# A change to a kernel

A Trainium2 kernel in Tile. Each change is traced through the code before it is run; then its result is given, and at the end why.

## The inputs

From the reference program:

~~~python
D_MODEL = 1024
BATCH = 1
SEQ = 512
DEPTH = 1
CHUNK = 64
Q_BLOCK = 128
EPS = 1e-6
D_MIX = D_MODEL
M_HEADS = 4
M_WIDTH = D_MIX // 2
M_HEAD_DIM = M_WIDTH // M_HEADS
CONV_WIDTH = 4
A_HEADS = 4
A_WIDTH = D_MIX - M_WIDTH
A_HEAD_DIM = A_WIDTH // A_HEADS
A_QK_DIM = A_HEAD_DIM // 2
IN_SIZES = (2 * M_WIDTH, M_WIDTH, M_WIDTH, M_HEADS, M_HEADS, A_WIDTH, A_WIDTH, A_WIDTH)
IN_COLS = sum(IN_SIZES)
IN_SPLITS = tuple(int(s) for s in np.cumsum(IN_SIZES)[:-1])
N_GROUPS = 4
EXPERTS_PER_GROUP = 8
N_EXPERTS = N_GROUPS * EXPERTS_PER_GROUP
TOP_K = 2
D_EXPERT = D_MODEL // 2
MOE_BLOCK = 256
PLE_DIM = 256
MIX_WIDTH = D_MODEL
POOL_WIDTH = MIX_WIDTH // 2
POOL_WINDOWS = (2, 4, 8, 16)
N_POOL_GROUPS = len(POOL_WINDOWS)
POOL_GROUP = POOL_WIDTH // N_POOL_GROUPS
HEAD_DIM = 64
ATTN_WIDTH = MIX_WIDTH - POOL_WIDTH
N_Q_HEADS = ATTN_WIDTH // HEAD_DIM
N_KV_HEADS = 2
GQA_GROUP = N_Q_HEADS // N_KV_HEADS
KV_WIDTH = N_KV_HEADS * HEAD_DIM
WINDOW = 128
BLOCK = 128
def setup_inputs(seed=0):
    out = dict(first_inputs(seed))
    for name, value in second_inputs(seed + 1).items():
        if name != "x":
            out[name + "_2"] = value
    return out
def setup_inputs(seed=0):
    import zlib
    import numpy as np
    out = dict(_drawn_inputs(seed))
    spreads = {}
    factors = {'norm1_w': 2.843,
     'b_igate': 64.0,
     'conv_b': 4.494,
     'm_norm_w': 3.349,
     'q_norm_w': 5.755,
     'k_norm_w': 4.75,
     'lambda_q1': 5.272,
     'a_norm_w': 3.881,
     'norm2_w': 3.847,
     'b_group': 6.177,
     'b_expert': 4.472,
     'attn_sinks_2': 200.0,
     'ln1_b_2': 2.889,
     'ln2_b_2': 3.154,
     'b_ple_gate_2': 8.0}
    for name, (base, spread) in spreads.items():
        noise = np.random.default_rng([zlib.crc32(name.encode()), seed]).standard_normal(out[name].shape)
        drawn = base * np.exp(spread * noise) if base else spread * noise
        out[name] = __import__('jax').numpy.asarray(drawn.astype(out[name].dtype))
    for name, factor in factors.items():
        out[name] = (out[name] * factor).astype(out[name].dtype)
    return out
~~~

## The kernel

This version passes the check below. Parts that the changes do not touch are left out, as marked.

~~~python
import math
from contextlib import ExitStack
import concourse.bass as bass
import concourse.tile as tile
from concourse import mybir
from concourse._compat import with_exitstack
F32 = mybir.dt.float32
F32R = mybir.dt.float32r
I32 = mybir.dt.int32
U32 = mybir.dt.uint32
AF = mybir.ActivationFunctionType
ALU = mybir.AluOpType
AX = mybir.AxisListType
PSUM = bass.MemoryType.PSUM
S, D = 512, 1024
NT = 4
EPS = 1e-6
BIG = 1e30
WB = 2112
LAMBDA_INIT = 0.8 - 0.6 * math.exp(0.0)
@with_exitstack
def hybrid_moe_block(ctx: ExitStack, tc: tile.TileContext, A, out):
    nc = tc.nc
    V, P, T, G = nc.vector, nc.scalar, nc.tensor, nc.gpsimd
    def bcast(ap, n, offset=0):
        return bass.AP(tensor=ap.tensor, offset=ap.offset + offset, ap=[[0, 128], [1, n]])
    const = ctx.enter_context(tc.tile_pool(name="const", bufs=1))
    small = ctx.enter_context(tc.tile_pool(name="small", bufs=4))
    big = ctx.enter_context(tc.tile_pool(name="big", bufs=3))
    psp = ctx.enter_context(tc.tile_pool(name="psp", bufs=2, space=PSUM))
    slots = ctx.enter_context(tc.tile_pool(name="slots", bufs=1, side="right"))
    NSLOT = 11
    RO = (10, 0, 1, 2, 4, 3, 5, 6, 7, 8, 9)
    def slot(i, dt=F32):
        return slots.tile([128, WB], dt, name=f"slot{i}", tag=f"s{i}")
    cur = {"raw": (0, 1), "hi": (2, 3), "lo": (4, 5), "n": 0}
    NPS = {"mm": 3, "sc": 2, "pt": 2, "po": 1}
    def bank(tag, shape=(128, 512)):
        return psp.tile(list(shape), F32, name=f"ps_{tag}", tag=tag, bufs=NPS[tag])
    def big_tile(shape, dt, name):
        return big.tile(shape, dt, name=name, tag="b16", bufs=3)
    def wload(parts, nk, n):
        raw = slot(cur["raw"][cur["n"] % 2])
        rv = raw[:, :nk * n].rearrange("p (k n) -> p k n", k=nk)
        o = 0
        for src, c, *ks in parts:
            if ks:
                nc.sync.dma_start(rv[:, ks[0]:ks[1]], src)
            else:
                nc.sync.dma_start(rv[:, :, o:o + c], src)
                o += c
        return rv
    def wsplit(rv, nk, n):
        hi = slot(cur["hi"][cur["n"] % 2], F32R)
        lo = slot(cur["lo"][cur["n"] % 2], F32R)
        cur["n"] += 1
        hv = hi[:, :nk * n].rearrange("p (k n) -> p k n", k=nk)
        lv = lo[:, :nk * n].rearrange("p (k n) -> p k n", k=nk)
        for h in range(2):
            s = slice(nk // 2 * h, nk // 2 * (h + 1))
            P.activation(hv[:, s], rv[:, s], AF.Copy)
            V.tensor_tensor(lv[:, s], rv[:, s], hv.bitcast(F32)[:, s], op=ALU.subtract)
        return hv, lv
    def wblock(parts, nk=8, n=256):
        return wsplit(wload(parts, nk, n), nk, n)
    def mm3(ps, lh, ll, rh, rl, first=True, last=True):
        seq = list(zip(lh, rh)) + list(zip(lh, rl)) + list(zip(ll, rh))
        for i, (a, b) in enumerate(seq):
            T.matmul(ps, a, b, start=first and i == 0, stop=last and i == len(seq) - 1)
    def rsqrt(dst, xh, n):
        t = small.tile([128, n], I32, name=f"rsi{n}")
        V.tensor_scalar(t, xh.bitcast(I32), 1, None, op0=ALU.logical_shift_right)
        y = small.tile([128, n], F32, name=f"rsy{n}")
        V.tensor_scalar(y.bitcast(I32), t, -1.0, 1593268703.0, op0=ALU.mult, op1=ALU.add)
        a = small.tile([128, n], F32, name=f"rsa{n}")
# ... lines 76 to 82 left out
    def run_all(*gens):
        gens = [iter(g) for g in gens]
        while gens:
            gens = [g for g in gens if next(g, StopIteration) is not StopIteration]
# ... lines 87 to 89 left out
    pA = es1.enter_context(tc.tile_pool(name="pA", bufs=1))
    esx = ExitStack()
    px = esx.enter_context(tc.tile_pool(name="px", bufs=2))
    xts = []
    n1row = px.tile([128, D], F32, name="n1row", bufs=1)
    for t in range(NT):
        xt = px.tile([128, D], F32, name="xt", bufs=4)
# ... lines 97 to 100 left out
    def wi(c0, n):
        return [(w_in[:, :, c0:c0 + n], n)]
    C_MV, C_MO, C_G, C_AQ, C_AK, C_AV = 1024, 1536, 2048, 2056, 2568, 3080
    jp = const.tile([128, 128], I32)
    G.iota(jp, pattern=[[1, 128]], base=0, channel_multiplier=-1)
    ident = const.tile([128, 128], F32)
    V.tensor_scalar(ident, jp, 0.0, None, op0=ALU.is_equal)
# ... lines 108 to 111 left out
    def half_ms(ss, n, eps):
        ms = small.tile([128, 1], F32, name="ms")
        V.tensor_scalar(ms, ss, 0.5 / n, 0.5 * eps, op0=ALU.mult, op1=ALU.add)
        return ms
    def turn(src, t, dh, dl, nch=8, c0=0):
        for j in range(0, nch, 4):
            pt = bank("pt", (128, 4, 128))
            for c in range(4):
                T.transpose(pt[:, c], src[:, (j + c) * 128:(j + c + 1) * 128], ident)
            ts = slice(t * 128, (t + 1) * 128)
            P.activation(dh[:, c0 + j:c0 + j + 4, ts], pt, AF.Copy)
            V.tensor_tensor(dl[:, c0 + j:c0 + j + 4, ts], pt, dh.bitcast(F32)[:, c0 + j:c0 + j + 4, ts], op=ALU.subtract)
    for t in range(NT):
        xn = px.tile([128, D], F32, name="xn")
        ss = small.tile([128, 1], F32, name="ss")
        P.activation(xn, xts[t], AF.Square, accum_out=ss)
        rs = small.tile([128, 1], F32, name="rs")
        rsqrt(rs, half_ms(ss, D, EPS), 1)
        V.scalar_tensor_tensor(xn, xts[t], rs, n1row, op0=ALU.mult, op1=ALU.mult)
# ... lines 131 to 134 left out
    wk = es1.enter_context(tc.tile_pool(name="wk", bufs=2, reuse_waits="tile"))
    tri_incl = pA.tile([128, 128], F32)
    V.tensor_scalar(tri_incl, jp, 0.0, None, op0=ALU.is_ge)
    tri_strict = const.tile([128, 128], F32)
    V.tensor_scalar(tri_strict, jp, 0.0, None, op0=ALU.is_gt)
    ones = const.tile([128, 128], F32)
    V.memset(ones, 1.0)
    maskadd = pA.tile([128, 128], F32)
    V.tensor_scalar(maskadd, jp, 0.0, -BIG, op0=ALU.is_lt, op1=ALU.mult)
    NR = 56
    vrow = pA.tile([NR, 128], F32)
    VC = {}
# ... lines 147 to 157 left out
    cols = const.tile([128, NR], F32)
    def col(nm, i=0):
        c = VC[nm] + i
        return cols[:, c:c + 1]
    lam4 = pA.tile([128, 4, 64], F32)
    for i, nm in enumerate(("lambda_q1", "lambda_k1", "lambda_q2", "lambda_k2")):
        G.dma_start(lam4[:, i], bcast(A[nm], 64))
    gb = pA.tile([128, 8], F32)
    G.dma_start(gb[:, 0:4], bcast(A["b_igate"], 4))
    G.dma_start(gb[:, 4:8], bcast(A["b_fgate"], 4))
    mnw = pA.tile([128, 128], F32)
    G.dma_start(mnw, bcast(A["m_norm_w"], 128))
    anw = pA.tile([128, 128], F32)
# ... lines 171 to 174 left out
    neglam = const.tile([128, 1], F32)
    le = small.tile([128, 2], F32, name="le")
    lj = small.tile([128, 64], F32, name="lj")
# ... lines 178 to 180 left out
    lx = small.tile([128, 2], F32, name="lx")
    P.activation(lx, le, AF.Exp)
    V.scalar_tensor_tensor(neglam, lx[:, 1:2], LAMBDA_INIT, lx[:, 0:1], op0=ALU.subtract, op1=ALU.subtract)
    wqk = const.tile([128, 1], F32)
    V.scalar_tensor_tensor(wqk, col("q_norm_w"), 0.125, col("k_norm_w"), op0=ALU.mult, op1=ALU.mult)
    V.tensor_scalar(anw, anw, 1.0 - LAMBDA_INIT, None, op0=ALU.mult)
    def tok_proj(w, t, ncol, c0=0):
        hi, lo = w
        ps = bank("mm")
        ts = slice(t * 128, (t + 1) * 128)
        mm3(ps[:, :ncol], [hTh[:, k, ts] for k in range(8)], [hTl[:, k, ts] for k in range(8)],
            [hi[:, k, c0:c0 + ncol] for k in range(8)], [lo[:, k, c0:c0 + ncol] for k in range(8)])
        return ps
    def feat_proj(w, c0):
        hi, lo = w
        ps = bank("mm")
        mm3(ps, [hi[:, k, c0:c0 + 128] for k in range(8)], [lo[:, k, c0:c0 + 128] for k in range(8)],
            [hTh[:, k] for k in range(8)], [hTl[:, k] for k in range(8)])
        return ps
    mv1 = slot(10)[:, :NT * 4 * 129].rearrange("p (t h d) -> p t h d", t=NT, h=4)
    gpre = pA.tile([128, NT, 8], F32)
# ... lines 202 to 205 left out
    def qk_slab(hd, i):
        if hd not in qks:
            qks[hd] = slot(6 + hd)
        return qks[hd][:, i * S:(i + 1) * S]
    def hm_slab(chunk, i):
        pr = (chunk // 2 + 2) % 4
        if pr not in hms:
            hms[pr] = slot(6 + pr, F32R)
        j = 2 * (chunk % 2) + i
        return hms[pr][:, j * S:(j + 1) * S]
    def qk_units(c0, b, is_k, blk=None):
        blk = blk or wblock(wi(c0 + 256 * b, 256))
        qn = []
        for t in range(NT):
            ps = tok_proj(blk, t, 256)
            sq = wk.tile([128, 256], F32, name="sq")
            P.activation(sq, ps[:, :256], AF.Square)
            q = wk.tile([128, 4, 64], F32, name="qn", bufs=5)
            P.activation(q, ps[:, :256].rearrange("p (g d) -> p g d", g=4), AF.Copy)
            ss = small.tile([128, 4], F32, name="qss")
            V.tensor_reduce(ss, sq.rearrange("p (g d) -> p g d", g=4), axis=AX.X, op=ALU.add)
            ms = small.tile([128, 4], F32, name="qms")
            V.tensor_scalar(ms, ss, 0.5 / 64, 0.5 * EPS, op0=ALU.mult, op1=ALU.add)
            rs = small.tile([128, 4], F32, name="qrs")
# ... lines 230 to 250 left out
    def copy_units(c0, b, dst):
        blk = wblock(wi(c0 + 256 * b, 256))
        for t in range(NT):
            ps = tok_proj(blk, t, 256)
            dst(t, b, ps[:, :256])
            yield
    def av_dst(t, b, ps):
        P.activation(av[:, t, 256 * b:256 * b + 256], ps, AF.Copy)
    def mv_dst(t, b, ps):
        P.activation(mv1[:, t, 2 * b:2 * b + 2, :128], ps.rearrange("p (h d) -> p h d", h=2), AF.Copy)
    def mo_units(b):
        n = 256 if b == 0 else 264
        blk = wblock(wi(C_MO + 256 * b, n), n=n)
        for t in range(NT):
            ps = tok_proj(blk, t, n)
            th = wk.tile([128, 256], F32, name="sq")
            P.activation(th, ps[:, :256], AF.Tanh, scale=0.5)
            if b:
                V.tensor_tensor(gpre[:, t], ps[:, 256:264], gb, op=ALU.add)
            V.tensor_scalar(tsg[:, t, 256 * b:256 * b + 256], th, 1.0, None, op0=ALU.add)
            yield
    def diff_units(h):
        po = bank("po", (128, NT, 128))
        r0s = small.tile([128, NT], F32, name="r0s")
        for t in range(NT):
            L = (t + 1) * 128
            ts = slice(t * 128, t * 128 + 128)
            nm = small.tile([128, 2], F32, name="nm")
            sm = small.tile([128, 2], F32, name="sm")
            p = []
            for c in range(2):
# ... lines 282 to 287 left out
                pc = wk.tile([128, S], F32, name=f"p{c}")
# ... lines 289 to 291 left out
            rr = small.tile([128, 2], F32, name="rr")
            V.reciprocal(rr, sm)
            V.tensor_copy(r0s[:, t:t + 1], rr[:, 0:1])
            cc = small.tile([128, 1], F32, name="cc")
# ... lines 296 to 300 left out
            aT = wk.tile([128, 4, 128], F32, name="aT")
# ... lines 302 to 304 left out
        o = wk.tile([128, NT, 128], F32, name="oh")
# ... lines 306 to 309 left out
    def norm_turn(o, wrow, eps, chunk):
        sq = wk.tile([128, NT, 128], F32, name="nsq", bufs=1)
        P.activation(sq, o, AF.Square)
        ss = small.tile([128, NT], F32, name="qss")
        V.tensor_reduce(ss, sq, axis=AX.X, op=ALU.add)
        ms = small.tile([128, NT], F32, name="qms")
        V.tensor_scalar(ms, ss, 0.5 / 128, 0.5 * eps, op0=ALU.mult, op1=ALU.add)
        rs = small.tile([128, NT], F32, name="qrs")
        rsqrt(rs, ms, NT)
        pt = bank("pt", (128, 4, 128))
# ... lines 320 to 322 left out
        ptf = pt.rearrange("p a b -> p (a b)")
# ... lines 324 to 326 left out
        V.tensor_tensor(hmTl[chunk], ptf, hmTh[chunk].bitcast(F32), op=ALU.subtract)
    gcol = pA.tile([128, NT, 4], F32)
    em = pA.tile([128, NT, 4], F32)
    mrow_d = tc.dram_tile([4, S], F32, name="mrow_d")
    def gates():
        gi = gpre[:, :, 0:4]
        gf = gpre[:, :, 4:8]
        gt = pA.tile([128, 6, NT, 4], F32, name="gt")
# ... lines 335 to 343 left out
        V.tensor_tensor(gcol, gi, pF, op=ALU.subtract)
# ... lines 345 to 348 left out
        grow = wk.tile([4, S], F32, name="p0")
        V.tensor_copy(grow, pg)
        Mrow = wk.tile([4, S], F32, name="p1")
        V.tensor_tensor_scan(Mrow, grow, grow, 0.0, op0=ALU.max, op1=ALU.max)
# ... lines 353 to 359 left out
    def mlstm_proj_units(h):
        blk = wblock([(w_in[:, :, h * 128:(h + 1) * 128], 128), (w_in[:, :, 512 + h * 128:512 + (h + 1) * 128], 128)])
        for i in range(2):
            ps = feat_proj(blk, 128 * i)
            ch = 4 * i + h
            y = wk.tile([128, S], F32, name=f"mqk{i}", bufs=2)
# ... lines 366 to 370 left out
            th = wk.tile([128, S], F32, name="cth", bufs=1)
# ... lines 372 to 375 left out
    def mlstm_units(h):
        q, k = mqk[h, 0], mqk[h, 1]
        MB = wk.tile([128, S], F32, name="MB", bufs=2)
        nc.sync.dma_start(MB, bass.AP(tensor=mrow_d.tensor, offset=mrow_d.offset + h * S, ap=[[0, 128], [1, S]]))
        V.tensor_scalar(MB, MB, -1.0, None, op0=ALU.mult)
        dm = wk.tile([128, 4, 128], F32, name="dm", bufs=1)
        V.tensor_tensor(dm, MB.rearrange("p (a b) -> p a b", a=4),
                        maskadd[:, None, :].to_broadcast([128, 4, 128]), op=ALU.add)
        PT = []
        for j in range(NT):
            n = S - 128 * j
            d = wk.tile([128, n], F32, name=f"D{j}", bufs=1)
# ... lines 388 to 395 left out
        o = wk.tile([128, NT, 128], F32, name="oh")
        for t in range(NT):
# ... lines 398 to 400 left out
            da = small.tile([128, 1], F32, name="da")
            V.tensor_scalar(da, pn[:, 128:129], -1.0, em[:, t, h:h + 1], op0=ALU.mult, op1=ALU.max)
            V.tensor_scalar(da, pn[:, 128:129], da, None, op0=ALU.max)
            rd = small.tile([128, 1], F32, name="rd")
# ... lines 405 to 427 left out
    def wo_tile(w, ws, ks, t, c0, n):
        ps = bank("mm")
        ts = slice(t * 128, (t + 1) * 128)
        mm3(ps[:, :n], [hmTh[k][:, ts] for k in ks], [hmTl[k][:, ts] for k in ks],
            [w[0][:, i, ws:ws + n] for i in range(len(ks))], [w[1][:, i, ws:ws + n] for i in range(len(ks))])
        xs = x1[:, t, c0:c0 + n]
        V.tensor_tensor(xs, ps[:, :n], xs, op=ALU.add)
    def woA_units():
        for b in range(4):
            w = wblock([(w_out[:, 4:8, 256 * b:256 * b + 256], 256, 0, 4), (w_out[:, 0:2, 256 * b:256 * b + 256], 256, 4, 6)],
                       nk=6, n=256)
            for t in range(NT):
                wo_tile(w, 0, (4, 5, 6, 7, 0, 1), t, 256 * b, 256)
                yield
    run_all(mlstm_units(2), mlstm_proj_units(3))
    nc.sync.dma_start(x1, x_in)
    run_all(mlstm_units(3), woA_units())
    woB = wblock([(w_out[:, 2:4], D)], nk=2, n=D)
    es1.close()
    wg_d = A["w_gate"].rearrange("o e (k p) n -> (o e) p k n", p=128)
    wu_d = A["w_up"].rearrange("o e (k p) n -> (o e) p k n", p=128)
    wd_d = A["w_down"].rearrange("o e (k p) n -> (o e) p k n", p=128)
    chunk_src = []
    for pr in range(16):
        for src in (wg_d, wu_d):
            for kh in range(2):
                for e in (2 * pr, 2 * pr + 1):
                    chunk_src.append(src[e, :, 4 * kh:4 * kh + 4, :])
        for nh in range(2):
            for e in (2 * pr, 2 * pr + 1):
                chunk_src.append(wd_d[e, :, :, 512 * nh:512 * nh + 512])
    chunks = []
    def load_chunks(upto):
        while len(chunks) < min(upto, len(chunk_src)):
            i = len(chunks)
            c = slot(RO[i % NSLOT])[:, :2048].rearrange("p (k n) -> p k n", k=4)
            nc.sync.dma_start(c, chunk_src[i])
            chunks.append(c)
    es_rt = ExitStack()
    prt = es_rt.enter_context(tc.tile_pool(name="prt", bufs=1, reuse_waits="tile"))
    es2 = ExitStack()
    pR = es2.enter_context(tc.tile_pool(name="pR", bufs=2, reuse_waits="tile"))
    wr = prt.tile([128, 8, 36], F32, name="wr")
    G.dma_start(wr[:, :, 0:4], A["w_group"].rearrange("o (k p) n -> p (o k) n", p=128))
    G.dma_start(wr[:, :, 4:36], A["w_expert"].rearrange("o (k p) n -> p (o k) n", p=128))
    rb = prt.tile([128, 36], F32, name="rb")
    G.dma_start(rb[:, 0:4], bcast(A["b_group"], 4))
    G.dma_start(rb[:, 4:36], bcast(A["b_expert"], 32))
    pin = prt.tile([128, NT, 256], F32, name="pin")
    G.dma_start(pin, A["p_2"].rearrange("a b (t p) c -> p (a b t) c", p=128))
    for k in range(8):
        V.tensor_scalar(wr[:, k], wr[:, k], col("norm2_w", k), None, op0=ALU.mult)
    ioti = pR.tile([128, 256], I32, name="ioti", bufs=1)
    G.iota(ioti, pattern=[[1, 256]], base=0, channel_multiplier=0)
    io256 = prt.tile([128, 256], F32, name="io256")
    G.tensor_copy(io256, ioti)
    iogi = pR.tile([128, 4, 8], I32, name="iogi", bufs=1)
    G.iota(iogi, pattern=[[1, 4], [0, 8]], base=0, channel_multiplier=0)
    iog = prt.tile([128, 32], F32, name="iog")
    G.tensor_copy(iog, iogi.rearrange("p a b -> p (a b)"))
    lg = prt.tile([128, NT, 40], F32, name="lg")
    G.memset(lg, -3.0e38)
    g8 = prt.tile([128, NT, 8], F32, name="g8")
    e8 = prt.tile([128, NT, 8], F32, name="e8")
    ef = prt.tile([128, NT, 2], F32, name="ef")
    oh = prt.tile([128, NT, 2, 32], F32, name="oh_e")
    tot = prt.tile([128, NT, 32], F32, name="tot")
    rk = prt.tile([128, NT, 2], F32, name="rk")
    slotn = prt.tile([128, NT, 2], F32, name="slotn")
    wt = prt.tile([128, NT, 2], F32, name="wt")
    h2h = big_tile([128, NT, D], F32R, "h2h")
    h2l = big_tile([128, NT, D], F32R, "h2l")
    def one_hot(oh_, sl, t, n):
        o = prt.tile([128, 256], F32, name="o1", bufs=2)
        V.tensor_scalar(o[:, :n], io256[:, :n], sl[:, t, 0:1], None, op0=ALU.is_equal)
        V.scalar_tensor_tensor(oh_[:, t, :n], io256[:, :n], sl[:, t, 1:2], o[:, :n], op0=ALU.is_equal, op1=ALU.add)
    def group_hot():
        return prt.tile([128, NT, 256], F32R, name="ohp", bufs=1)
    def route_tile(t):
        xr = x1[:, t]
        s2 = small.tile([128, 2], F32, name="s2")
        for j in range(2):
            sq = pR.tile([128, 512], F32, name="sq2")
            P.activation(sq, xr[:, 512 * j:512 * j + 512], AF.Square, accum_out=s2[:, j:j + 1])
        hT = pR.tile([128, 8, 128], F32, name="h2T")
        for j in range(2):
            pt = bank("pt", (128, 4, 128))
            for c in range(4):
                T.transpose(pt[:, c], xr[:, (4 * j + c) * 128:(4 * j + c + 1) * 128], ident)
            P.activation(hT[:, 4 * j:4 * j + 4], pt, AF.Copy)
        ss = small.tile([128, 1], F32, name="ss")
        V.tensor_tensor(ss, s2[:, 0:1], s2[:, 1:2], op=ALU.add)
        rs = small.tile([128, 1], F32, name="rs")
# ... lines 521 to 527 left out
        gix = small.tile([128, 8], U32, name="gix")
        V.max_index(gix, g8[:, t], lg[:, t, 0:8])
        gf_ = small.tile([128, 1], F32, name="gixf")
        V.tensor_copy(gf_, gix[:, 0:1])
        el = small.tile([128, 32], F32, name="el")
# ... lines 533 to 535 left out
        eix = small.tile([128, 8], U32, name="eix")
# ... lines 537 to 544 left out
        oj = small.tile([128, 2, 32], F32, name="oj")
        V.tensor_tensor(oj, oh[:, t], pc[:, None, :].to_broadcast([128, 2, 32]), op=ALU.mult)
        V.tensor_reduce(rk[:, t], oj, axis=AX.X, op=ALU.add)
        far = small.tile([128, 2], F32, name="far")
        V.tensor_scalar(far, rk[:, t], 64.0, -65536.0, op0=ALU.is_ge, op1=ALU.mult)
        near = small.tile([128, 2], F32, name="near")
        V.scalar_tensor_tensor(near, ef[:, t], 64.0, rk[:, t], op0=ALU.mult, op1=ALU.add)
        V.tensor_tensor(slotn[:, t], near, far, op=ALU.add)
        one_hot(hot0, slotn, t, 256)
        P.activation(h2h[:, t], xr, AF.Copy, scale=rs)
        if t < NT - 1:
            h2 = pR.tile([128, D], F32, name="h2", bufs=1)
            P.activation(h2, xr, AF.Copy, scale=rs)
            G.tensor_tensor(h2l[:, t], h2, h2h.bitcast(F32)[:, t], op=ALU.subtract)
        else:
            for j in (0, 512):
                V.scalar_tensor_tensor(h2l[:, t, j:j + 512], xr[:, j:j + 512], rs, h2h.bitcast(F32)[:, t, j:j + 512],
                                       op0=ALU.mult, op1=ALU.subtract)
    hot0 = group_hot()
    load_chunks(NSLOT)
    for t in range(NT):
        wo_tile(woB, 0, (2, 3), t, 0, 512)
        wo_tile(woB, 512, (2, 3), t, 512, 512)
        route_tile(t)
    es2.close()
    es3 = ExitStack()
    mp = es3.enter_context(tc.tile_pool(name="mp", bufs=2, reuse_waits="tile"))
    def evict_x(xT, j, ps, nb, n):
        if (j // nb) % 2:
            w = cols[:, VC["norm2_w"] + j:VC["norm2_w"] + j + nb, None]
            V.tensor_tensor(xT[:, j:j + nb, :n], ps, w.to_broadcast([128, nb, n]), op=ALU.mult)
        else:
            for c in range(nb):
                P.activation(xT[:, j + c, :n], ps[:, c], AF.Copy, scale=col("norm2_w", j + c))
    def dispatch(oh_, n, by_tile=False):
        xT = mp.tile([128, 8, 256], F32, name="xT", bufs=1)
        nb = 512 // n
        def part(ps, j, c, t):
            ds_ = slice((j + c) * 128, (j + c) * 128 + 128)
            for i, hh in enumerate((h2h, h2l)):
                T.matmul(ps[:, c], hh[:, t, ds_], oh_[:, t, :n],
                         start=i == 0 and t == 0 and (c == 0 or not by_tile), stop=i == 1 and t == NT - 1,
                         skip_group_check=by_tile)
        if by_tile:
            pss = [bank(b, (128, nb, n)) for b in ("mm", "mm", "mm", "po")]
            for t in range(NT):
                for j in range(4):
                    for c in range(nb):
                        part(pss[j], nb * j, c, t)
            for j in range(4):
                evict_x(xT, nb * j, pss[j], nb, n)
            return xT
        for j in range(0, 8, nb):
            ps = bank("pt", (128, nb, n))
# ... lines 599 to 601 left out
            evict_x(xT, j, ps, nb, n)
        return xT
    def turn_hot(oh_, c0, n):
        pt = bank("pt", (128, NT, 128))
        for t in range(NT):
            T.transpose(pt[:n, t], oh_.bitcast(F32)[:, t, c0:c0 + n], ident)
        oT = mp.tile([128, NT, 128], F32R, name="oT", bufs=2)
        P.activation(oT[:n], pt[:n], AF.Copy)
        return oT
    def expert_rows(xT, c0, n, hot, wsrc):
        ne = n // 64
        gu = []
        for m in range(2):
            ps = bank("mm")
            for kh in range(2):
                for k in range(4):
                    for e in range(ne):
                        T.matmul(ps[64 * e:64 * e + 64], xT[:, 4 * kh + k, c0 + 64 * e:c0 + 64 * e + 64],
                                 wsrc(m, kh, e, k),
                                 start=kh == 0 and k == 0, stop=kh == 1 and k == 3, skip_group_check=True)
            gu.append(ps)
        oT, ws = hot()
        sl = mp.tile([128, 512], F32, name="sl", bufs=1)
        P.activation(sl[:n], gu[0][:n], AF.Silu)
        V.tensor_tensor(sl[:n], sl[:n], gu[1][:n], op=ALU.mult)
        pt = bank("pt", (128, 4, 128))
        for c in range(4):
            T.transpose(pt[:, c, :n], sl[:n, c * 128:(c + 1) * 128], ident[:n, :n])
        hT = mp.tile([128, 4, 128], F32, name="hT", bufs=1)
        P.activation(hT[:, :, :n], pt[:, :, :n], AF.Copy)
        for nh in range(2):
            ps = bank("mm")
            for k in range(4):
                for e in range(ne):
                    T.matmul(ps[64 * e:64 * e + 64], hT[:, k, 64 * e:64 * e + 64], wsrc(2, nh, e, k),
                             start=k == 0, stop=k == 3, skip_group_check=True)
            yh = mp.tile([128, 512], F32R, name="yh", bufs=2)
            yl = mp.tile([128, 512], F32R, name="yl", bufs=2)
            P.activation(yh[:n], ps[:n], AF.Copy, scale=ws[:n])
            V.scalar_tensor_tensor(yl[:n], ps[:n], ws[:n], yh.bitcast(F32)[:n], op0=ALU.mult, op1=ALU.subtract)
            for t in range(NT):
                pc = bank("sc")
                T.matmul(pc, oT[:n, t], yh[:n], start=True, stop=False)
                T.matmul(pc, oT[:n, t], yl[:n], start=False, stop=True)
                xs = x1[:, t, 512 * nh:512 * nh + 512]
                V.tensor_tensor(xs, pc, xs, op=ALU.add)
    xT = dispatch(hot0, 256, by_tile=True)
    gw = prt.tile([128, NT, 8], F32, name="gw")
# ... lines 650 to 657 left out
    wd = prt.tile([128, NT, 2, 32], F32, name="wd")
    V.tensor_tensor(wd, oh, wt[:, :, :, None].to_broadcast([128, NT, 2, 32]), op=ALU.mult)
    V.tensor_tensor(wd[:, :, 0], wd[:, :, 0], wd[:, :, 1], op=ALU.add)
    wds = prt.tile([128, NT, 32, 2], F32R, name="wds")
    V.tensor_copy(wds[:, :, :, 0], wd[:, :, 0])
    V.tensor_tensor(wds[:, :, :, 1], wd[:, :, 0], wds.bitcast(F32)[:, :, :, 0], op=ALU.subtract)
    def slot_weights(oh_, c0, pr):
        pw = bank("po", (128, 4))
        for t in range(NT):
            T.matmul(pw, oh_[:, t, c0:c0 + 128], wds[:, t, 2 * pr:2 * pr + 2].rearrange("p e i -> p (e i)"),
                     start=t == 0, stop=t == NT - 1)
        ws = mp.tile([128, 1], F32, name="ws", bufs=3)
        for e in range(2):
            V.tensor_reduce(ws[64 * e:64 * e + 64], pw[64 * e:64 * e + 64, 2 * e:2 * e + 2], axis=AX.X, op=ALU.add)
        return ws
    def overflow():
# ... lines 674 to 676 left out
        novi = prt.tile([128, 32], I32, name="novi")
        V.tensor_scalar(novi, pcn, 1.0, -1.0, op0=ALU.max, op1=ALU.add)
        V.tensor_scalar(novi, novi, 6, None, op0=ALU.logical_shift_right)
        nov = prt.tile([128, 32], F32, name="nov")
        V.tensor_copy(nov, novi)
        oincl = prt.tile([128, 32], F32, name="oincl")
        V.tensor_tensor_scan(oincl, nov, nov, 0.0, op0=ALU.add, op1=ALU.bypass)
        obase = prt.tile([128, 32], F32, name="obase")
        V.tensor_tensor(obase, oincl, nov, op=ALU.subtract)
        novt = prt.tile([1, 1], I32, name="novt")
        V.tensor_copy(novt, oincl[0:1, 31:32])
        n_over = nc.values_load(novt[0:1, 0:1], min_val=0, max_val=15)
        with tc.If(n_over > 0):
            rki = prt.tile([128, NT, 2], I32, name="rki")
            V.tensor_copy(rki, rk)
            rqi = prt.tile([128, 2, NT, 2], I32, name="rqi")
            V.tensor_scalar(rqi[:, 0], rki, 6, None, op0=ALU.logical_shift_right)
            V.tensor_scalar(rqi[:, 1], rki, 63, None, op0=ALU.bitwise_and)
            rq = prt.tile([128, 2, NT, 2], F32, name="rq")
            V.tensor_copy(rq, rqi)
            osl = prt.tile([128, NT, 2], F32, name="osl")
            for t in range(NT):
                oj = small.tile([128, 2, 32], F32, name="oj")
                V.tensor_tensor(oj, oh[:, t], obase[:, None, :].to_broadcast([128, 2, 32]), op=ALU.mult)
                b0 = small.tile([128, 2], F32, name="ob0")
                V.tensor_reduce(b0, oj, axis=AX.X, op=ALU.add)
                q0 = small.tile([128, 2], F32, name="q0")
# ... lines 704 to 706 left out
                V.tensor_tensor(b0, b0, rq[:, 1, t], op=ALU.add)
                V.tensor_tensor(osl[:, t], b0, q0, op=ALU.subtract)
            ce = prt.tile([1, 16, 32], F32, name="oce")
            V.tensor_tensor(ce, io256[0:1, :16, None].to_broadcast([1, 16, 32]),
                            oincl[0:1, None, :].to_broadcast([1, 16, 32]), op=ALU.is_ge)
            oe = prt.tile([1, 16], F32, name="oe")
            V.tensor_reduce(oe, ce, axis=AX.X, op=ALU.add)
            oei = prt.tile([1, 16], I32, name="oei")
            V.tensor_scalar(oei, oe, 31.0, None, op0=ALU.min)
            oetab = tc.dram_tile([16, 1], I32, name="oetab")
            with nc.allow_non_contiguous_dma(reason="a small table"):
                nc.sync.dma_start(oetab.rearrange("b o -> o b"), oei)
            with tc.For_i(0, n_over, 1) as i:
                ei = prt.tile([1, 1], I32, name="lei")
                nc.sync.dma_start(ei, oetab[bass.ds(i, 1)])
                ev = nc.sync.value_load(ei[0:1, 0:1], min_val=0, max_val=31)
                oh_ = group_hot()
                pw = bank("po", (128, 2))
                for t in range(NT):
                    one_hot(oh_, osl, t, 64)
                    for c in range(2):
                        o = prt.tile([128, 256], F32, name="o1", bufs=2)
                        V.tensor_scalar(o[:, :64], io256[:, :64], osl[:, t, c:c + 1], None, op0=ALU.is_equal)
                        T.matmul(pw[:64, 0:1], o[:, :64], wt[:, t, c:c + 1], start=t == 0 and c == 0,
                                 stop=t == NT - 1 and c == 1)
                ws = mp.tile([128, 1], F32, name="ws", bufs=3)
                V.tensor_copy(ws[:64], pw[:64, 0:1])
                xT = dispatch(oh_, 64)
                oT = turn_hot(oh_, 0, 64)
                def wsrc(m, half, e, k):
                    w = mp.tile([128, 512], F32, name="lw", bufs=2)
                    src = (wg_d, wu_d, wd_d)[m][bass.ds(ev, 1)].rearrange("e p k n -> p (e k) n")
                    nc.sync.dma_start(w, src[:, 4 * half + k] if m < 2 else src[:, k, 512 * half:512 * half + 512])
                    return w
                expert_rows(xT, 0, 64, lambda: (oT, ws), wsrc)
                V.tensor_scalar(osl, osl, -64.0, None, op0=ALU.add)
    for g in range(8):
        if g:
            oh_ = group_hot()
            sl = small.tile([128, NT, 2], F32, name="slp")
# ... lines 747 to 752 left out
        for i in range(2):
            pr = 2 * g + i
            def wsrc(m, half, e, k):
                c = 12 * pr + 4 * m + 2 * half
                if e == 0 and k == 0:
                    load_chunks(c + NSLOT)
                return chunks[c + e][:, k]
            def hot():
                return turn_hot(oh_, 128 * i, 128), slot_weights(oh_, 128 * i, pr)
            expert_rows(xT, 128 * i, 128, hot, wsrc)
        if g == 0:
            overflow()
    es3.close()
    cur.update(raw=(RO[5], RO[6]), hi=(RO[7], RO[8]), lo=(RO[9], RO[10]), n=0)
    w_in2 = A["w_in_2"].rearrange("o (k p) n -> p (o k) n", p=128)
    def wi2(*spans):
        return wblock([(w_in2[:, :, a:b], b - a) for a, b in spans])
    ple = tc.dram_tile([S, D], F32, name="ple")
    pw_h, pw_l = wblock([(A["w_ple_2"].rearrange("o (k p) n -> p (o k) n", p=128), D)], nk=2, n=D)
    kv = wi2((1024, 1280))
    pT = slot(RO[0], F32R)[:, :4 * S].rearrange("p (i k s) -> p i k s", i=2, k=2)
    for k in range(2):
        pt = bank("pt", (128, 4, 128))
        for t in range(NT):
            T.transpose(pt[:, t], pin[:, t, k * 128:(k + 1) * 128], ident)
        ptf = pt.rearrange("p a b -> p (a b)")
        P.activation(pT[:, 0, k], ptf, AF.Copy)
        V.tensor_tensor(pT[:, 1, k], ptf, pT.bitcast(F32)[:, 0, k], op=ALU.subtract)
    es_rt.close()
    es_y = ExitStack()
    py = es_y.enter_context(tc.tile_pool(name="py", bufs=2, reuse_waits="tile"))
    for t in range(NT):
        ts = slice(t * 128, (t + 1) * 128)
        pst = py.tile([128, D], F32, name="pst")
        for h in range(2):
            ps = bank("mm")
            hs = slice(512 * h, 512 * h + 512)
            mm3(ps, [pT[:, 0, k, ts] for k in range(2)], [pT[:, 1, k, ts] for k in range(2)],
                [pw_h[:, k, hs] for k in range(2)], [pw_l[:, k, hs] for k in range(2)])
            P.activation(pst[:, hs], ps, AF.Copy, scale=0.5)
        nc.scalar.dma_start(ple[ts], pst)
    es_y.close()
    h_h = big_tile([128, 8, S], F32R, "h_h")
    h_l = big_tile([128, 8, S], F32R, "h_l")
    def tok3(w, t, ncol, c0=0):
        hi, lo = w
        ps = bank("mm")
        ts = slice(t * 128, (t + 1) * 128)
        mm3(ps[:, :ncol], [h_h[:, k, ts] for k in range(8)], [h_l[:, k, ts] for k in range(8)],
            [hi[:, k, c0:c0 + ncol] for k in range(8)], [lo[:, k, c0:c0 + ncol] for k in range(8)])
        return ps
    def feat3(w, c0, ps=None, a=0, b=S):
        hi, lo = w
        ps = ps or bank("mm")
        mm3(ps[:, a:b], [hi[:, k, c0:c0 + 128] for k in range(8)], [lo[:, k, c0:c0 + 128] for k in range(8)],
            [h_h[:, k, a:b] for k in range(8)], [h_l[:, k, a:b] for k in range(8)])
        return ps
    def quad(i):
        return slot(i, F32R)[:, :4 * S].rearrange("p (c s) -> p c s", c=4)
    yTh = quad(RO[1]), quad(RO[2])
    yTl = quad(RO[3]), quad(RO[4])
    es6 = ExitStack()
    pa = es6.enter_context(tc.tile_pool(name="pa", bufs=2, reuse_waits="tile"))
    scr = pa.tile([128, NT, 2, 256], F32, name="sc")
    ndi = scr.bitcast(I32)[:, 0, 0]
    G.iota(ndi, pattern=[[1, 256]], base=-128, channel_multiplier=-1)
# ... lines 819 to 822 left out
    V.tensor_tensor(ob, ob, ob2, op=ALU.add)
    bias = slot(RO[0])[:, :2048].rearrange("p (c g j) -> p c g j", c=4, g=2)
    for c in range(4):
        for g in range(2):
            V.scalar_tensor_tensor(bias[:, c, g], nd, 2.0 ** -(4 * g + c + 1), ob, op0=ALU.mult, op1=ALU.add)
    sink = pa.tile([128, 2, 4], F32, name="sink", bufs=1)
    nc.scalar.dma_start(sink.rearrange("p a b -> p (a b)"), bcast(A["attn_sinks_2"], 8))
    wp = pa.tile([128, 4, 128], F32, name="wp", bufs=1)
    nc.scalar.dma_start(wp, A["w_pool_2"].rearrange("o g c d -> c (o g) d"))
    cnt = pa.tile([128, 16], I32, name="cnt", bufs=1)
    G.iota(cnt, pattern=[[1, 16]], base=1, channel_multiplier=0)
    cfix = pa.tile([128, 5, 16], F32, name="cfix", bufs=1)
# ... lines 835 to 838 left out
    kT = [pa.tile([128, S], F32, name=f"kT{g}", bufs=1) for g in range(2)]
    vv = pa.tile([128, NT, 128], F32, name="vv", bufs=1)
    ya = pa.tile([128, NT, 512], F32, name="ya", bufs=1)
    pads = [pa.tile([128, 16 + S], F32, name=f"pad{i}", bufs=1) for i in range(3)]
# ... lines 843 to 846 left out
    def swa_units(c, qT):
        sc = pa.tile([128, NT, 2, 256], F32, name="sc")
        mx = small.tile([128, NT, 2], F32, name="wmx")
        for n in range(NT):
            j0 = 0 if n else 128
            for g in range(2):
                ps = bank("sc")
                T.matmul(ps[:, j0:256], qT[:, n * 128:(n + 1) * 128], kT[g][:, (n - 1) * 128 + j0:(n + 1) * 128],
                         start=True, stop=True)
                V.scalar_tensor_tensor(sc[:, n, g, j0:], ps[:, j0:256], 0.125, bias[:, c, g, j0:],
                                       op0=ALU.mult, op1=ALU.add)
            V.tensor_reduce(mx[:, n], sc[:, n, :, j0:], axis=AX.X, op=ALU.max)
# ... lines 859 to 861 left out
        V.tensor_tensor(mx, mx, sk, op=ALU.max)
        nm = small.tile([128, NT, 2], F32, name="wnm")
        V.tensor_scalar(nm, mx, -1.0, None, op0=ALU.mult)
        es_ = small.tile([128, NT, 2], F32, name="wes")
        V.tensor_tensor(es_, nm, sk, op=ALU.add)
        P.activation(es_, es_, AF.Exp)
        sm = small.tile([128, NT, 2], F32, name="wsm")
        po = bank("po", (128, NT, 2, 64))
        for n in range(NT):
# ... lines 871 to 873 left out
            eT = pa.tile([128, 2, 2, 128], F32, name="eT")
# ... lines 875 to 889 left out
        V.tensor_tensor(sm, sm, es_, op=ALU.add)
        rr = small.tile([128, NT, 2], F32, name="wrr")
# ... lines 892 to 896 left out
    def pool_group(g, ps):
# ... lines 898 to 906 left out
        dT = pa.tile([128, S], F32, name="dT", bufs=1)
# ... lines 908 to 914 left out
    def q_units(b):
        q0 = 512 + 128 * b
        w = wi2(*[(q0 + 256 * g + 64 * c, q0 + 256 * g + 64 * c + 64) for c in range(2) for g in range(2)])
        for c in range(2):
            ps = feat3(w, 128 * c)
            qT = pa.tile([128, S], F32, name="qT")
            P.activation(qT, ps, AF.Copy)
            qTs[2 * b + c] = qT
            yield
    def u_units(b):
        w = wi2((256 * b, 256 * b + 256))
        for c in range(2):
            ps = feat3(w, 128 * c)
            pool_group(2 * b + c, ps)
            yield
    for t in range(NT):
        turn(x1[:, t], t, h_h, h_l)
        ps = tok3(kv, t, 128, 128)
        V.tensor_copy(vv[:, t], ps[:, :128])
    ps = feat3(kv, 0)
# ... lines 935 to 938 left out
    ALPHA = 2.0 ** 0.25
    def wo2_block(r0, nh):
        return wblock([(w_out2[:, r0:r0 + 4, 512 * nh:512 * nh + 512], 512)], nk=4, n=512)
    def wo2_tile(w, ks, t, nh):
        ps = bank("mm")
        ts = slice(t * 128, (t + 1) * 128)
        mm3(ps, [yTh[k // 4][:, k % 4, ts] for k in ks], [yTl[k // 4][:, k % 4, ts] for k in ks],
            [w[0][:, i] for i in range(4)], [w[1][:, i] for i in range(4)])
        xs = x1[:, t, 512 * nh:512 * nh + 512]
        if ks[0] == 0:
            V.scalar_tensor_tensor(xs, xs, ALPHA, ps, op0=ALU.mult, op1=ALU.add)
        else:
            V.tensor_tensor(xs, ps, xs, op=ALU.add)
    def wo2A_units():
        for nh in range(2):
            w = wo2_block(0, nh)
            for t in range(NT):
                wo2_tile(w, (0, 1, 2, 3), t, nh)
                yield
# ... lines 958 to 961 left out
    for n in range(NT):
        turn(ya[:, n], n, yTh[1], yTl[1], nch=4)
    es6.close()
    es7 = ExitStack()
    pv = es7.enter_context(tc.tile_pool(name="pv", bufs=2, reuse_waits="tile"))
    def row(nm):
        t = pv.tile([128, D], F32, name="row")
        nc.scalar.dma_start(t, bcast(A[nm], D))
        return t
    bst = [const.tile([128, 2, 6], F32, name=f"bst{t}") for t in range(NT)]
    def ln_stats(t, h):
        V.bn_stats(bst[t][:, h], x1[:, t, 512 * h:512 * h + 512])
    def layer_norm(t, gr, br):
        mv = small.tile([128, 2], F32, name="bmv")
        V.bn_aggr(mv, bst[t])
        ve = small.tile([128, 1], F32, name="ms")
        V.tensor_scalar(ve, mv[:, 1:2], 0.5, 0.5e-5, op0=ALU.mult, op1=ALU.add)
        rs = small.tile([128, 1], F32, name="rs")
        rsqrt(rs, ve, 1)
        V.scalar_tensor_tensor(x1[:, t], x1[:, t], mv[:, 0:1], gr, op0=ALU.subtract, op1=ALU.mult)
        V.scalar_tensor_tensor(x1[:, t], x1[:, t], rs, br, op0=ALU.mult, op1=ALU.add)
    gr, br = row("ln1_g_2"), row("ln1_b_2")
# ... lines 984 to 991 left out
    w_ff2 = A["w_ff2_2"].rearrange("o (g k p) n -> p (o g) k n", p=128, k=8)
    es7.close()
    es7 = ExitStack()
    pf = es7.enter_context(tc.tile_pool(name="pf", bufs=2, reuse_waits="tile"))
    pv = pf
    for hf in range(2):
        qs = [pf.tile([128, 4, S], F32R, name=f"fq{i}", bufs=1) for i in range(3)] + [quad(RO[i]) for i in range(5)]
        fh = [qs[2 * (i // 4)][:, i % 4] for i in range(16)]
        fl = [qs[2 * (i // 4) + 1][:, i % 4] for i in range(16)]
        def ff1_out(i, ps):
            r = pf.tile([128, S], F32, name="fr")
            P.activation(r, ps, AF.Relu)
            V.tensor_tensor(r, ps, r, op=ALU.mult)
            P.activation(fh[i], r, AF.Copy)
            V.tensor_tensor(fl[i], r, fh[i].bitcast(F32), op=ALU.subtract)
        for b in range(8):
            c0 = 2048 * hf + 256 * b
            w = wblock([(w_ff1[:, :, c0:c0 + 256], 256)])
            if hf == 0 and b == 0:
                ps2 = [bank("mm"), bank("mm")]
                for a in (0, 256):
                    for c in range(2):
# ... lines 1014 to 1021 left out
        for nb in range(4):
            cs = slice(256 * nb, 256 * nb + 256)
            last = hf == 1 and nb == 3
            pss = [bank("mm"), bank("mm"), bank("sc"), bank("sc")]
            ws = {}
            def ff2(t, kg):
                hi, lo = ws[kg]
                ts = slice(t * 128, (t + 1) * 128)
                mm3(pss[t][:, :256], [fh[8 * kg + k][:, ts] for k in range(8)], [fl[8 * kg + k][:, ts] for k in range(8)],
                    [hi[:, k, :256] for k in range(8)], [lo[:, k, :256] for k in range(8)],
                    first=kg == 0, last=kg == 1)
            def done(t):
                xs = x1[:, t, cs]
                if hf == 0:
                    V.scalar_tensor_tensor(xs, xs, ALPHA, pss[t][:, :256], op0=ALU.mult, op1=ALU.add)
                else:
                    V.tensor_tensor(xs, xs, pss[t][:, :256], op=ALU.add)
                    if nb % 2:
                        ln_stats(t, nb // 2)
            for kg in range(2):
                ws[kg] = wblock([(w_ff2[:, 2 * hf + kg, :, cs], 256)])
                if not last:
                    for t in range(NT):
# ... lines 1045 to 1055 left out
    pv = es8.enter_context(tc.tile_pool(name="pz", bufs=2, reuse_waits="tile"))
    bg = row("b_ple_gate_2")
    pl = [pv.tile([128, D], F32, name=f"pl{t}", bufs=1) for t in range(NT)]
# ... lines 1059 to 1062 left out
    for b in range(4):
        cs = slice(256 * b, 256 * b + 256)
        w = wblock([(w_pg[:, :, cs], 256)])
        for t in range(NT):
            ps = tok3(w, t, 256)
            z = pv.tile([128, 256], F32, name="z", bufs=4)
# ... lines 1069 to 1074 left out
_INS = ["x", "norm1_w", "w_in", "b_igate", "b_fgate", "conv_w", "conv_b", "m_norm_w", "q_norm_w", "k_norm_w",
# ... lines 1076 to 1079 left out
def kernel(**inputs):
# ... lines 1081 to 1085 left out
    for name in _INS:
        a = _np.ascontiguousarray(inputs[name])
        arrays[f"in_{name}_dram"] = a
        aps[name] = nc.dram_tensor(f"in_{name}_dram", a.shape, mybir.dt.from_np(a.dtype), kind="ExternalInput").ap()
    out = nc.dram_tensor("out_0_dram", (1, S, D), F32, kind="ExternalOutput").ap()
# ... lines 1091 to 1095 left out
~~~

## The check

Each version is built for the chip and then run in the instruction-level simulator with its race detector on. The run must end, and the outputs must be finite and agree with the reference within bounds. A version can fail by a data race, a semaphore race, a deadlock, NaN or inf, wrong values, a read of memory that it has not written, or a refusal by the build. The simulator fills memory that was never written with NaN and refuses most reads of bytes that still belong to an earlier tile. Tile gives a tile its slot at its first write; tiles of one tag take their slots in the order in which the code first writes them, while other ready work may be reordered; a deadlock over slots is found when the kernel is built.

## Change 1, to the kernel above

~~~diff
--- before.py
+++ after.py
@@ -457,11 +457,14 @@
             for e in (2 * pr, 2 * pr + 1):
                 chunk_src.append(wd_d[e, :, :, 512 * nh:512 * nh + 512])
     chunks = []
+    ring = {"n": 0}
+    def next_slot(dt=F32):
+        ring["n"] += 1
+        return slot(RO[(ring["n"] - 1) % NSLOT], dt)
     def load_chunks(upto):
         while len(chunks) < min(upto, len(chunk_src)):
-            i = len(chunks)
-            c = slot(RO[i % NSLOT])[:, :2048].rearrange("p (k n) -> p k n", k=4)
-            nc.sync.dma_start(c, chunk_src[i])
+            c = next_slot()[:, :2048].rearrange("p (k n) -> p k n", k=4)
+            nc.sync.dma_start(c, chunk_src[len(chunks)])
             chunks.append(c)
     es_rt = ExitStack()
     prt = es_rt.enter_context(tc.tile_pool(name="prt", bufs=1, reuse_waits="tile"))
@@ -475,6 +478,8 @@
     G.dma_start(rb[:, 4:36], bcast(A["b_expert"], 32))
     pin = prt.tile([128, NT, 256], F32, name="pin")
     G.dma_start(pin, A["p_2"].rearrange("a b (t p) c -> p (a b t) c", p=128))
+    praw = prt.tile([128, 2, D], F32, name="praw")
+    G.dma_start(praw, A["w_ple_2"].rearrange("o (k p) n -> p (o k) n", p=128))
     for k in range(8):
         V.tensor_scalar(wr[:, k], wr[:, k], col("norm2_w", k), None, op0=ALU.mult)
     ioti = pR.tile([128, 256], I32, name="ioti", bufs=1)
@@ -740,7 +745,32 @@
                     return w
                 expert_rows(xT, 0, 64, lambda: (oT, ws), wsrc)
                 V.tensor_scalar(osl, osl, -64.0, None, op0=ALU.add)
+    ple = tc.dram_tile([S, D], F32, name="ple")
+    def ple_rows():
+        wv = [next_slot(F32R)[:, :2 * D].rearrange("p (k n) -> p k n", k=2) for _ in range(2)]
+        P.activation(wv[0], praw, AF.Copy)
+        V.tensor_tensor(wv[1], praw, wv[0].bitcast(F32), op=ALU.subtract)
+        pT = next_slot(F32R)[:, :4 * S].rearrange("p (i k s) -> p i k s", i=2, k=2)
+        for k in range(2):
+            pt = bank("pt", (128, 4, 128))
+            for t in range(NT):
+                T.transpose(pt[:, t], pin[:, t, k * 128:(k + 1) * 128], ident)
+            ptf = pt.rearrange("p a b -> p (a b)")
+            P.activation(pT[:, 0, k], ptf, AF.Copy)
+            V.tensor_tensor(pT[:, 1, k], ptf, pT.bitcast(F32)[:, 0, k], op=ALU.subtract)
+        for t in range(NT):
+            ts = slice(t * 128, (t + 1) * 128)
+            for h in range(2):
+                ps = bank("mm")
+                hs = slice(512 * h, 512 * h + 512)
+                mm3(ps, [pT[:, 0, k, ts] for k in range(2)], [pT[:, 1, k, ts] for k in range(2)],
+                    [wv[0][:, k, hs] for k in range(2)], [wv[1][:, k, hs] for k in range(2)])
+                pst = mp.tile([128, 512], F32, name="pst", bufs=1)
+                P.activation(pst, ps, AF.Copy, scale=0.5)
+                nc.scalar.dma_start(ple[ts, hs], pst)
     for g in range(8):
+        if g == 4:
+            ple_rows()
         if g:
             oh_ = group_hot()
             sl = small.tile([128, NT, 2], F32, name="slp")
@@ -763,35 +793,13 @@
         if g == 0:
             overflow()
     es3.close()
-    cur.update(raw=(RO[5], RO[6]), hi=(RO[7], RO[8]), lo=(RO[9], RO[10]), n=0)
+    es_rt.close()
+    FR = [RO[(ring["n"] + i) % NSLOT] for i in range(NSLOT)]
+    cur.update(raw=(FR[0], FR[1]), hi=(FR[2], FR[3]), lo=(FR[4], FR[5]), n=0)
     w_in2 = A["w_in_2"].rearrange("o (k p) n -> p (o k) n", p=128)
     def wi2(*spans):
         return wblock([(w_in2[:, :, a:b], b - a) for a, b in spans])
-    ple = tc.dram_tile([S, D], F32, name="ple")
-    pw_h, pw_l = wblock([(A["w_ple_2"].rearrange("o (k p) n -> p (o k) n", p=128), D)], nk=2, n=D)
     kv = wi2((1024, 1280))
-    pT = slot(RO[0], F32R)[:, :4 * S].rearrange("p (i k s) -> p i k s", i=2, k=2)
-    for k in range(2):
-        pt = bank("pt", (128, 4, 128))
-        for t in range(NT):
-            T.transpose(pt[:, t], pin[:, t, k * 128:(k + 1) * 128], ident)
-        ptf = pt.rearrange("p a b -> p (a b)")
-        P.activation(pT[:, 0, k], ptf, AF.Copy)
-        V.tensor_tensor(pT[:, 1, k], ptf, pT.bitcast(F32)[:, 0, k], op=ALU.subtract)
-    es_rt.close()
-    es_y = ExitStack()
-    py = es_y.enter_context(tc.tile_pool(name="py", bufs=2, reuse_waits="tile"))
-    for t in range(NT):
-        ts = slice(t * 128, (t + 1) * 128)
-        pst = py.tile([128, D], F32, name="pst")
-        for h in range(2):
-            ps = bank("mm")
-            hs = slice(512 * h, 512 * h + 512)
-            mm3(ps, [pT[:, 0, k, ts] for k in range(2)], [pT[:, 1, k, ts] for k in range(2)],
-                [pw_h[:, k, hs] for k in range(2)], [pw_l[:, k, hs] for k in range(2)])
-            P.activation(pst[:, hs], ps, AF.Copy, scale=0.5)
-        nc.scalar.dma_start(ple[ts], pst)
-    es_y.close()
     h_h = big_tile([128, 8, S], F32R, "h_h")
     h_l = big_tile([128, 8, S], F32R, "h_l")
     def tok3(w, t, ncol, c0=0):
@@ -809,8 +817,8 @@
         return ps
     def quad(i):
         return slot(i, F32R)[:, :4 * S].rearrange("p (c s) -> p c s", c=4)
-    yTh = quad(RO[1]), quad(RO[2])
-    yTl = quad(RO[3]), quad(RO[4])
+    yTh = quad(FR[7]), quad(FR[8])
+    yTl = quad(FR[9]), quad(FR[10])
     es6 = ExitStack()
     pa = es6.enter_context(tc.tile_pool(name="pa", bufs=2, reuse_waits="tile"))
     scr = pa.tile([128, NT, 2, 256], F32, name="sc")
@@ -821,7 +829,7 @@
     V.tensor_scalar(ob, nd, 0.0, -BIG, op0=ALU.is_gt, op1=ALU.mult)
     V.tensor_scalar(ob2, nd, -128.0, -BIG, op0=ALU.is_le, op1=ALU.mult)
     V.tensor_tensor(ob, ob, ob2, op=ALU.add)
-    bias = slot(RO[0])[:, :2048].rearrange("p (c g j) -> p c g j", c=4, g=2)
+    bias = slot(FR[6])[:, :2048].rearrange("p (c g j) -> p c g j", c=4, g=2)
     for c in range(4):
         for g in range(2):
             V.scalar_tensor_tensor(bias[:, c, g], nd, 2.0 ** -(4 * g + c + 1), ob, op0=ALU.mult, op1=ALU.add)
@@ -995,7 +1003,7 @@
     pf = es7.enter_context(tc.tile_pool(name="pf", bufs=2, reuse_waits="tile"))
     pv = pf
     for hf in range(2):
-        qs = [pf.tile([128, 4, S], F32R, name=f"fq{i}", bufs=1) for i in range(3)] + [quad(RO[i]) for i in range(5)]
+        qs = [pf.tile([128, 4, S], F32R, name=f"fq{i}", bufs=1) for i in range(3)] + [quad(FR[6 + i]) for i in range(5)]
         fh = [qs[2 * (i // 4)][:, i % 4] for i in range(16)]
         fl = [qs[2 * (i // 4) + 1][:, i % 4] for i in range(16)]
         def ff1_out(i, ps):
~~~

### Trace

1. The hunks, in order.
- `ring`/`next_slot` replace `i % NSLOT` in `load_chunks`. This touches tags s0..s10 of `slots` (bufs=1 each).
- `praw`, a new [128, 2, 1024] F32 tile in `prt` (8192 bytes per partition), is filled by a GpSimd DMA.
- `ple` moves up and `ple_rows()` is new. It uses three `next_slot(F32R)` tiles, two "pt" banks, eight "mm" banks, `pst` in `mp` (2048 bytes, bufs=1) and stores on the scalar queue.
- `if g == 4: ple_rows()` goes in before that trip's dispatch.
- After the loop, `es_rt.close()` moves up, `FR` replaces `RO`, and the old ple block with pool `py` goes.
- `yTh`, `yTl`, `bias` and the `qs` quads take FR[6]..FR[10].

2. The ring on its own. `load_chunks(NSLOT)` before routing makes chunks 0..10 with `ring["n"]` from 0 to 11, so chunk i sits in RO[i % 11], as in the old code. At pr=0, m=0, half=0, c=0, and `load_chunks(11)` adds nothing. At half=1, c=2, and `load_chunks(13)` adds chunks 11 and 12 in ring positions 0 and 1, the places of chunks 0 and 1. The reads of those two were issued in the half=0 loop just above. Up to g=3 the numbering therefore equals that of the passing code.

3. Each load call reuses exactly the two places just finished. What is live when `ple_rows()` is called at g=4? The last call before it is pr=7 (g=3, i=1), m=2, half=1: `c = 12 * pr + 4 * m + 2 * half` = 84 + 8 + 2 = 94, then `load_chunks(c + NSLOT)` = `load_chunks(105)`. Chunks 0..104 now exist and `ring["n"]` = 105. The matmuls after that call read chunks 94 and 95, the last of pr=7. The chunks still to be read are 96..104, nine of them, so two of the eleven places come free.

4. How many does `ple_rows` take? `for _ in range(2)` takes two for `wv`, and `pT = next_slot(F32R)` takes a third.
- wv[0]: position 105 % 11 = 6, the place of chunk 94 (94 % 11 = 6). Its readers are earlier in the code.
- wv[1]: position 106 % 11 = 7, the place of chunk 95 (95 % 11 = 7). Same.
- pT: position 107 % 11 = 8, the place of chunk 96 (96 % 11 = 8), with tag s6 since RO[8] = 6.

Chunk 96 = 12 * 8 is the first gate chunk of pr=8. It is read by `chunks[c + e][:, k]` with c=96, e=0, in `expert_rows` for g=4, i=0, which comes after `ple_rows` in the code.

5. Can pT get that place before those reads? The tag has bufs=1, and the release of a tile depends on all its accessors, so chunk 96's place comes back only after pr=8's eight-trip gate loop has read its k=0..3. The first write of pT is `P.activation(pT[:, 0, k], ptf, AF.Copy)` with k=0, and it waits for that release.

6. Might the scheduler simply run pr=8's gate matmuls ahead of `ple_rows`? They write `ps = bank("mm")`. In `ple_rows`, eight `bank("mm")` tiles stand before that one in the code, and tiles of one tag are first written in code order. Each of the eight is first written by `mm3(ps, [pT[:, 0, k, ts] ...` whose first operand is pT. So the gate bank of pr=8 cannot have its first write until matmuls that read pT have been issued. The cycle is: pT write → release of chunk 96 → gate matmul of pr=8 → "mm" order → mm3 of `ple_rows` → pT write. Reordering of other ready work does not break it, since each edge is a data, slot or tag-order edge.

7. A second path, through the "pt" banks. `NPS["pt"]` is 2, and `ple_rows` takes two "pt" tiles, one per k. Both are held until the activation and the subtract into pT have read them. The rebuild of xT for g=4 calls dispatch, which without `by_tile` takes `ps = bank("pt", (128, nb, n))`; the call itself is in left-out lines, so this path only supports step 6 and is not needed for it.

8. Do later loads add to it? At pr=8, c=96, `load_chunks(107)` adds chunks 105 and 106 at positions 108 % 11 = 9 and 109 % 11 = 10, the places of chunks 97 and 98. Those DMAs wait for pr=8 reads of chunks 97 and 98 that follow in the code. Nothing reads chunks 105 and 106 until pr=8's m=2, half=0 gives c=104, so these DMAs are late but make no cycle by themselves. Until then the prefetch distance is effectively 8 rather than 11, and a call that adds two still waits on reads that do not need those two.

9. The operands of `ple_rows`. `wv[0]` is [128, 2, 1024] from 2048 of 2112 columns, matching `praw`. ScalarE writes F32R, VectorE subtracts from SBUF, and pT is 2·2·512 = 2048 columns. The transposes read `pin`, loaded before, and `ident` in const. Each `ps` is one 512-column bank. PSUM is read by ScalarE and VectorE only. `praw` is written whole by its DMA before the first read, and Tile orders that. `pst` with bufs=1 is reused after its store's release. All of these are legal.

10. After the loop: `ring["n"]` = 192 + 3 = 195, 195 % 11 = 8, so FR starts at RO[8], and FR is a permutation of the eleven tags. raw, hi and lo take FR[0..5], bias FR[6], yT FR[7..10]: disjoint. The quads FR[6..10] match the old five places RO[0..4]: bias, then the four yT. `pin` and `praw` have no reader after `es_rt.close()` in the printed lines. These changes close.

11. Space: `praw` adds 8 KiB and `pst` 2 KiB while `prt`, `mp`, `slots` and `big` are open. The total is not formed here, so a refusal for space remains possible but unsupported.

12. Weighing. The certain fault is pT taking the place of chunk 96, one place more than the two free. The release depends on matmuls of pr=8 that the "mm" tag places behind matmuls reading pT. It holds on every schedule and is met while the build assigns slots, before any value is computed. The forecast is a deadlock over slots found at build. The only rival is a refusal for space, which no printed total supports.

Verdict before the run: it deadlocks (chance of passing: 3 in 100).

### Result

The version deadlocked.

~~~text
DeadlockException: Deadlock detected!
Tile ohp_6338 (needed by I-6343, InstTensorScalarPtr from kernel.py::508) is waiting for a slot of tag 'ohp' (without tag= or offset=, a tile's tag is its name) of pool 'prt' (bufs=1); all of that tag's slots are held by ohp_5966.
Tile o1_6347 (needed by I-6348, InstTensorScalarPtr from kernel.py::507) is waiting for a slot of tag 'o1' (without tag= or offset=, a tile's tag is its name) of pool 'prt' (bufs=2); all of that tag's slots are held by o1_6341, o1_6344.
Tile ps_pt_5982 (needed by I-5983, InstMatmult from kernel.py::590) is waiting for a slot of tag 'pt' of pool 'psp' (bufs=2); all of that tag's slots are held by ps_pt_5872, ps_pt_5879.
Tile slot7_5871 (needed by I-5877, InstActivation from kernel.py::759) is waiting for a slot of tag 's7' of pool 'slots' (bufs=1); all of that tag's slots are held by slot7_5741.
Tile slot8_6057 (needed by I-6058, InstDMACopy from kernel.py::467) is waiting for a slot of tag 's8' of pool 'slots' (bufs=1); all of that tag's slots are held by slot8_5752.
Tile slot9_6059 (needed by I-6060, InstDMACopy from kernel.py::467) is waiting for a slot of tag 's9' of pool 'slots' (bufs=1); all of that tag's slots are held by slot9_5754.
Tile slot10_6069 (needed by I-6070, InstDMACopy from kernel.py::467) is waiting for a slot of tag 's10' of pool 'slots' (bufs=1); all of that tag's slots are held by slot10_5764.
Tile slot0_6071 (needed by I-6072, InstDMACopy from kernel.py::467) is waiting for a slot of tag 's0' of pool 'slots' (bufs=1); all of that tag's slots are held by slot0_5766.
Tile slot1_6082 (needed by I-6083, InstDMACopy from kernel.py::467) is waiting for a slot of tag 's1' of pool 'slots' (bufs=1); all of that tag's slots are held by slot1_5802.
Tile slot2_6084 (needed by I-6085, InstDMACopy from kernel.py::467) is waiting for a slot of tag 's2' of pool 'slots' (bufs=1); all of that tag's slots are held by slot2_5804.
[cut]
~~~

## Trying a fix

Steps 4 to 6 found this fault. slot7_5871 is pT, whose first write I-5877 waits for s7, held by chunk 96, slot7_5741; RO[8] is 7, not step 4's 6. The repair must leave three finished places at g=4 and keep later loads behind finished reads.

~~~diff
--- before.py
+++ after.py
@@ -786,5 +786,5 @@
                 c = 12 * pr + 4 * m + 2 * half
                 if e == 0 and k == 0:
-                    load_chunks(c + NSLOT)
+                    load_chunks(c + NSLOT if c >= 104 else min(c + NSLOT, max(c + NSLOT - 3, 104)))
                 return chunks[c + e][:, k]
             def hot():
~~~

At c=94 loading stops at 104 chunks, so ple_rows takes the places of chunks 93, 94 and 95, all read earlier. From c=96 to 102 each load reuses only read places, and at c=104 chunks 112 to 114 take the three ple places. The count still ends at 195, so FR holds. The remaining risk is space for praw and pst, or a value fault that the deadlock hid; neither has printed support. Chance of passing: 85 in 100.

The patched version passed the check.

The run confirms that the build orders the patched version and its values agree; it was not run on a chip. It tests the bound only as a whole, so neither half, before or after `ple_rows`, is proven alone. The try said that the repair must also keep later loads behind finished reads, which is more than this deadlock asks: as step 8 found, a load whose place is read later in the code, by matmuls that do not need the new chunk, is late but closes no cycle. The patch cures the fault and gives up up to three chunks of prefetch near g=4. The same bound could stand in `load_chunks`. The space that the forecast doubted sufficed.

## Why change 1 failed

The deciding rule, from the check and the code: a slot of `bufs=1` returns only after its tile's readers, and tiles of one tag are first written in code order. Before the change, the ple block stood after the expert loop, when all chunk reads had been issued, and each load call in the loop reused two places whose readers came earlier.

On a chip. The build stops while the instructions are being ordered, so no program exists and nothing reaches a chip.

The trace in hindsight. Steps 3 to 6 decided it: nine live chunks, two free places, three taken. The tag that step 4 names is corrected in the try; its position and chunk stand.

Step 7 rested on left-out lines for the dispatch call; the message prints a "pt" wait from a matmul in dispatch, with both slots held by ps_pt_5872 and ps_pt_5879, the two "pt" tiles of `ple_rows`. That closes a cycle too: those tiles wait for the write of pT, pT waits for the readers of chunk 96, and those readers take the `xT` that dispatch rebuilds, though the assignment itself is in left-out lines. The "mm" order of step 6 is not among the printed lines, which are cut, so it rests on the code and the tag rule alone. Step 11's doubt about space is settled by the patched version, which keeps `praw` and `pst` and passed. The recount 192 + 3 = 195, 195 % 11 = 8, holds.

To carry over. When a change takes extra places from a prefetch ring of single-buffer tags, count the places whose readers are all issued at that point in the code, and trace whether the reader of the next one waits for the new tile, through data, another tag's order or another tag's held slots.
